# A change to a kernel

A Trainium2 kernel in raw Bass. Each change is traced through the code before it is run; then its result is given, and at the end why.

## The inputs

From the reference program:

~~~python
D_MODEL = 2048
BATCH = 1
SEQ = 512
DEPTH = 1
CHUNK = 64
N_MEM = 256
RMS_EPS = 1e-5
NEG_INF = -1e30
A_HEAD_DIM = 64
A_WIDTH = D_MODEL // 4
A_HEADS = A_WIDTH // A_HEAD_DIM
A_PREV_CHUNKS = 8
A_MAX_REL = 128
B_HEAD_DIM = 64
B_WIDTH = D_MODEL // 2
B_HEADS = B_WIDTH // B_HEAD_DIM
B_LORA_W = 64
B_LORA_A = 64
B_LORA_V = 32
B_LORA_G = 160
B_GN_EPS = 64e-5
C_HEAD_DIM = 64
C_WIDTH = D_MODEL // 4
C_HEADS = C_WIDTH // C_HEAD_DIM
C_KV_HEADS = 2
C_KV_WIDTH = C_KV_HEADS * C_HEAD_DIM
C_WINDOW = 128
C_PREV_CHUNKS = C_WINDOW // CHUNK - 1
T5_BUCKETS = 32
T5_MAX_DIST = 128
MIX_WIDTH = A_WIDTH + B_WIDTH + C_WIDTH
X_HEADS = 4
X_HEAD_DIM = 128
X_WIDTH = X_HEADS * X_HEAD_DIM
D_FF = 4 * D_MODEL
B_SHIFT_SIZES = (B_WIDTH, B_WIDTH, B_WIDTH, B_LORA_W, B_LORA_A, B_LORA_G)
B_SHIFT_WIDTH = sum(B_SHIFT_SIZES)
B_SHIFT_SPLITS = [int(i) for i in np.cumsum(B_SHIFT_SIZES)[:-1]]
B_OFF = 3 * A_WIDTH
C_OFF = B_OFF + B_SHIFT_WIDTH
~~~

The reference program's inputs, by name, type and shape:

~~~text
x: float32 [1, 512, 2048]
mem: float32 [1, 256, 2048]
norm_mix: float32 [1, 2048]
w_in: float32 [1, 2048, 5664]
w_vres_down: float32 [0, 2048, 32]
w_out: float32 [1, 2048, 2048]
a_rel_bias: float32 [1, 257, 8]
rwkv_mu: float32 [1, 3360]
rwkv_mu_vres: float32 [0, 32]
rwkv_w0: float32 [1, 1024]
rwkv_w_up: float32 [1, 64, 1024]
rwkv_a0: float32 [1, 1024]
rwkv_a_up: float32 [1, 64, 1024]
rwkv_v0: float32 [0, 1024]
rwkv_v_up: float32 [0, 32, 1024]
rwkv_g_up: float32 [1, 160, 1024]
rwkv_k_k: float32 [1, 1024]
rwkv_k_a: float32 [1, 1024]
rwkv_r_k: float32 [1, 16, 64]
rwkv_ln_w: float32 [1, 1024]
rwkv_ln_b: float32 [1, 1024]
c_sinks: float32 [1, 8]
t5_bias: float32 [32, 8]
norm_x: float32 [1, 2048]
norm_mem: float32 [1, 2048]
x_wq: float32 [1, 2048, 512]
x_wk: float32 [1, 2048, 512]
x_wv: float32 [1, 2048, 512]
x_wo: float32 [1, 512, 2048]
norm_mlp: float32 [1, 2048]
mlp_w1: float32 [1, 2048, 8192]
mlp_w2: float32 [1, 8192, 2048]
norm_final: float32 [2048]
~~~

## The kernel

This version passes the check below. Parts that the changes do not touch are left out, as marked.

~~~python
from contextlib import ExitStack
import numpy as np
import concourse.bass as bass
from concourse import mybir
F32 = mybir.dt.float32
F32R = mybir.dt.float32r
ALU = mybir.AluOpType
ACT = mybir.ActivationFunctionType
P = 128
SEQ, D, N_MEM, D_FF = 512, 2048, 256, 8192
TT = SEQ // P
KT = D // P
L = 64
NC = SEQ // L
# ... lines 15 to 27 left out
G_XK, G_XV = G_IN, G_IN + 1
G_WR, G_WA = G_IN + 2, G_IN + 4
G_XQ, G_XO, G_MLP = G_IN + 6, G_IN + 7, G_IN + 8
MLP_CHUNKS = 8
G_ALL = G_MLP + 4 * MLP_CHUNKS
FT = D_FF // MLP_CHUNKS // P
RMS_EPS, GN_EPS = 1e-5, 64e-5
# ... lines 35 to 41 stand in the diff
LEVELS = [2, 4, 8, 16, 32]
def hybrid_layer(nc, x, mem, gains, w_lora, w_pairs, w_rest, pair_prm, fin_prm, gup_tail, lora_mu,
                 a_line, c_line, sinks, norm_final, out):
    top = ExitStack()
    with top:
        def alloc(stack):
            return lambda name, shape, dt=F32: stack.enter_context(nc.sbuf_tensor(name, shape, dt))
        def sem(name):
            return top.enter_context(nc.semaphore(name))
        sb = alloc(top)
        act_hi = sb("act_hi", [P, KT, SEQ], F32R)
        act_lo = sb("act_lo", [P, KT, SEQ], F32R)
# ... lines 54 to 56 left out
        ident = sb("ident", [P, P])
        gain = sb("gain", [P, 4, KT])
        diag = sb("diag", [P, TT, P])
        ssq = sb("ssq", [P, TT, 4])
        tiny = sb("tiny", [P, 1])
        rms = sb("rms", [P, 8])
        ps = top.enter_context(nc.psum_tensor("ps", [P, 8, 512], F32))
# ... lines 64 to 67 left out
        x_mix = s1("x_mix", [P, TT, D])
# ... lines 69 to 106 left out
        qk = s4("qk", [P, 2, 2, SEQ])
        bias = s4("bias", [P, 2, A_KEYS])
        vt = s4("vt", [P, TT, 640])
        att_p = s4("att_p", [P, 4, A_KEYS])
        att_pT = s4("att_pT", [P, 2, A_KEYS])
        att_c = s4("att_c", [P, 4, 4])
        sink = s4("sink", [P, 8])
# ... lines 114 to 137 left out
        x_in = [sem(f"x_in{t}") for t in range(TT)]
# ... lines 139 to 141 left out
        HALF = (slice(0, L), slice(L, P))
        def chunks(buf):
            return buf[:, :].rearrange("p (c t) -> p c t", c=NC)
        def bank(b):
            return ps[:, b, :]
        def falling(v):
            return v[:, ::-1]
        def over_chunks(m):
            return m.rearrange("p (o t) -> p o t", o=1).to_broadcast([P, NC, L])
        def col(buf, i):
            return buf[:, i:i + 1]
        def width_of(kind):
            return 2 * {"lora": LORA_W, "pair": PAIR_W, "rest": REST_W}[kind]
# ... lines 155 to 166 left out
                return g - G_A, C_TILES // 3 + g - G_A
            return None, None
        S_XK, S_XV, S_WR, S_WA, S_XQ, S_XO, S_MLP = 0, 1, 2, 6, 10, 11, 15
        RWKV_KT = list(range(4, 12))
        ATT_KT = [0, 1, 2, 3, 12, 13, 14, 15]
# ... lines 172 to 179 stand in the diff
            return 3 + kt % 5
        def a_window(i):
            return 0, P * (i + 1)
# ... lines 183 to 190 stand in the diff
            def unit(n_wait, slot, dst_w, src):
                if n_wait is not None:
                    sp.wait_ge(s["w_split"], n_wait)
                sp.dma_start(w_raw[:, slot, 0:dst_w], src).then_inc(w_landed[slot], 16)
            for t in range(TT):
# ... lines 196 to 206 left out
            for t in range(TT):
                sp.wait_ge(s["out_ready"], t + 1)
                sp.dma_start(out[t * P:(t + 1) * P, :], h[:, t, :]).then_inc(s["out_stored"], 16)
            sp.wait_ge(s["out_stored"], 16 * TT)
        @block.gpsimd
        def _(pool):
            steps = [0]
            def step(ins):
                steps[0] += 1
                ins.then_inc(s["pool_step"], 1)
                pool.wait_ge(s["pool_step"], steps[0])
            pool.dma_start(gain[:, :, :], gains).then_inc(s["gain_in"], 16)
            step(nc.gpsimd.memset(ident[:, :], 0.0))
            step(nc.gpsimd.affine_select(out=ident[:, :], in_=ident[:, :], compare_op=ALU.not_equal, fill=1.0,
                                         base=0, pattern=[[-1, P]], channel_multiplier=1))
            pool.sem_inc(s["zeroed"], 1)
            pool.wait_ge(s["tr_mm"], KT)
# ... lines 224 to 266 left out
            for g in range(G_C, G_IN):
# ... lines 268 to 271 left out
                if fin:
                    pool.wait_ge(s["rstd_ready"], f + 1)
                    step(nc.gpsimd.tensor_tensor(yc[:, :], yc[:, :], ysq[:, :], ALU.mult))
                    pool.wait_ge(s["fprm_in"], 32 * (f + 1))
                    step(nc.gpsimd.tensor_scalar(yc[:, :], yc[:, :], col(fprm, 0), col(fprm, 1), ALU.mult, ALU.add))
                    step(nc.gpsimd.tensor_tensor(yc[:, :], yc[:, :], bonv[f % 3][:, :], ALU.add))
                    pool.wait_ge(s["gate_ev"], f + 1)
                    nc.gpsimd.tensor_tensor(yc[:, :], yc[:, :], gs[:, :], ALU.mult).then_inc(s["y_fin"], 1)
# ... lines 280 to 284 left out
                if g == G_IN - 1:
# ... lines 286 to 289 left out
                    for i, t in enumerate((8, A_TILES + 5)):
                        pool.dma_start(att_pT[:, i, :], scr_qkv[t // 3, t % 3]).then_inc(s["v_in"], 16)
                b, _ = qkv_block(g)
                if b is not None and g < G_IN - 1:
                    pool.wait_ge(s["in_evac"], 3 * (g + 1))
                    for m in range(3):
                        pool.dma_start(scr_qkv[b, m], pad[m][:, 1:1 + SEQ]).then_inc(s["qkv_stored"], 16)
            pool.dma_start(sink[:, :], sinks.to_broadcast([P, 8])).then_inc(s["sink_in"], 16)
# ... lines 298 to 304 stand in the diff
                    n = 2 * t + half
                    line, w = (a_line, A_KEYS) if t < 4 else (c_line, C_KEYS)
                    head = n if t < 4 else (t - 4) + 4 * half
                    if n == 1:
                        for f in range(PAIRS):
                            pool.dma_start(y_in[:, f, :], scr_y[f]).then_inc(s["y_landed"], 16)
                    if n == 5:
                        pool.wait_ge(s["y_lo"], PAIRS)
# ... lines 313 to 327 stand in the diff
            pool.wait_ge(s["w_split"], UNITS * G_ALL)
            pool.dma_start(gain_out, norm_final.to_broadcast([P, D])).then_inc(s["gout_in"], 16)
        @block.scalar
        def _(act):
            def copy(dst, src, scale=1.0):
                return nc.scalar.activation(dst, src, ACT.Copy, scale=scale)
            def hi(slot, landed, dst, used):
# ... lines 335 to 337 left out
                copy(dst, w_raw[:, slot, 0:dst.shape[-1]]).then_inc(s["w_hi_done"], 1)
# ... lines 339 to 344 left out
            def square_sum(t, j, src, junk):
                nc.scalar.activation(junk, src, ACT.Square, accum_out=ssq[:, t, j:j + 1])
                act.drain()
# ... lines 348 to 351 left out
            def load_tables(func):
                nc.scalar.activation(tiny[:, :], ident[:, 0:1], func)
                act.drain()
            def set_squares(sidx, nb):
                for t in range(TT):
                    act.wait_ge(s["bank_evac"], 4 * sidx + t + 1)
                    square_sum(t, nb, h[:, t, nb * 512:(nb + 1) * 512], relu_t[:, t % 2, :])
            def normed_hi(k, kt, b, gidx, dst, n):
                act.wait_ge(s["tr_mm"], KT * k + kt + 1)
                copy(dst[:, kt, :], ps[:, b, 0:n], scale=gain[:, gidx, kt:kt + 1]).then_inc(s["norm_hi"], 1)
# ... lines 362 to 375 left out
            def position(p, g):
# ... lines 377 to 385 left out
                if p == 0 and elem:
                    act.wait_ge(s["small_prm"], q + 1)
                    act.wait_ge(s["zw_mm"], q + 1)
                    nc.scalar.activation(sg[:, :], bank(4), ACT.Tanh, scale=0.5,
                                         bias=col(prm2, HALF_W0)).then_inc(s["zw_ev"], 1)
                    act.wait_ge(s["za_mm"], q + 1)
                    nc.scalar.activation(aa[:, :], bank(5), ACT.Tanh, scale=0.5,
                                         bias=col(prm2, HALF_A0)).then_inc(s["za_ev"], 1)
                if p == 2 and elem:
                    act.wait_ge(s["shifted"], q + 1)
                    nc.scalar.activation(pad[0][:, 1:1 + SEQ], kk_[:, :], ACT.Square,
                                         scale=col(prm, K_K)).then_inc(s["sq_k"], 1)
# ... lines 398 to 402 left out
                if p == 3 and elem:
                    act.wait_ge(s["vtok_mm"], q + 1)
                    copy(v_tok[par][:, :], bank(3)).then_inc(s["vtok_ev"], 1)
                if p == 4 and elem:
                    act.wait_ge(s["cum_ready"], q + 1)
                    nc.scalar.activation(g_pad[:, :, 1:1 + L], chunks(cs), ACT.Exp, scale=-LOGW).then_inc(s["g_ready"], 1)
                    nc.scalar.activation(g_inv[:, :], cs[:, :], ACT.Exp, scale=LOGW).then_inc(s["g_ready"], 1)
                if p == 5 and fin:
                    act.wait_ge(s["gate_mm"], f + 1)
                    copy(gs[:, :], bank(5)).then_inc(s["gate_ev"], 1)
# ... lines 413 to 420 left out
                if p == 9 and elem:
                    act.wait_ge(s["ktok_mm"], q + 1)
                    copy(k_tok[par][:, :], bank(3)).then_inc(s["ktok_ev"], 1)
                if p == 13 and elem:
                    act.wait_ge(s["btok_mm"], q + 1)
                    copy(b_tok[par][:, :], bank(3)).then_inc(s["btok_ev"], 1)
            for g in range(G_IN):
                _, (c, chain), (f, fin) = stages(g)
                if fin:
                    act.wait_ge(s["y_mm"], f + 1)
                    copy(yb[:, :], bank(7)).then_inc(s["y_ev"], 1)
                for u in range(UNITS):
# ... lines 433 to 435 left out
                    if g == 1 and u == 0:
                        act.wait_ge(s["lora_shift"], 1)
                        nc.scalar.activation(lora[0:L, 0, :], lora[0:L, 0, :], ACT.Tanh).then_inc(s["lora_act"], 1)
                        nc.scalar.activation(lora[:, 1:3, :], lora[:, 1:3, :], ACT.Tanh, scale=0.5).then_inc(s["lora_act"], 1)
                    if chain:
                        act.wait_ge(s["z_mm"], NC * c + u + 1)
                        copy(z_s[:, :], ps[:, 6, 0:L]).then_inc(s["z_ev"], 1)
                    position(3 * u, g)
                    if chain:
                        act.wait_ge(s["u_mm"], NC * c + u + 1)
                        copy(u_s[:, :], ps[:, 6, L:2 * L]).then_inc(s["u_ev"], 1)
# ... lines 447 to 450 left out
                elif g == 1:
                    act.wait_ge(s["lora_shift"], 1)
                elif qkv_block(g - 1)[0] is not None:
                    act.wait_ge(s["qkv_stored"], 48 * (qkv_block(g - 1)[1] + 1))
                else:
                    act.wait_ge(s["bon_ev"], g - G_PAIR)
                b, _ = qkv_block(g)
                act.wait_ge(s["w_used"], UNITS * (g + 1))
                for m in range(3):
# ... lines 460 to 489 stand in the diff
                    v = UNITS * (g - G_XK) + u
                    hi_next(g, u)
                    if v < TT:
                        act.wait_ge(s["vt_mm"], v + 1)
                        copy(vt[:, v, :], ps[:, 6:8, :].rearrange("p a b -> p (a b)")[:, 0:640]).then_inc(s["vt_ev"], 1)
                    if 4 <= v < 4 + PAIRS:
                        act.wait_ge(s["y_landed"], 16 * PAIRS)
                        copy(act_hi[:, v, :], y_in[:, v - 4, :]).then_inc(s["y_hi"], 1)
                    for st in att_steps(v) if g < G_WA else ():
                        att_step(st)
                    if g >= G_WA and u % 4 == 0 and v > UNITS * (G_WA - G_XK):
                        nb = (v - UNITS * (G_WA - G_XK)) // 4 - 1
                        set_squares(S_WA + nb, nb)
# ... lines 503 to 505 left out
            load_tables(ACT.Exp)
            for u in range(UNITS):
                hi_next(G_XQ, u)
            for kb in range(2):
                act.wait_ge(s["xvt_mm"], kb + 1)
                copy(xv_tok[:, kb, :], bank(6)).then_inc(s["xvt_ev"], 1)
            for st in range(16 + 3):
                n = st
                if n < 16:
# ... lines 515 to 517 left out
                    nc.scalar.activation(x_p[:, n % 4, :], x_s[:, n % 2, :], ACT.Exp, bias=x_c[:, n % 4, 1:2],
                                         accum_out=x_c[:, n % 4, 2:3]).then_inc(s["xp_exp"], 1)
                n = st - 2
                if 0 <= n < 16:
# ... lines 522 to 524 left out
                    copy(x_pT[:, n % 2, :], ps[:, 2 + n % 2, 0:N_MEM]).then_inc(s["xpT_ev"], 1)
                n = st - 3
                if n >= 0 and n % 4 == 3:
                    act.wait_ge(s["xo_mm"], n + 1)
                    copy(mid_hi[:, n // 4, :], bank(4 + (n // 4) % 2)).then_inc(s["xo_hi"], 1)
# ... lines 530 to 545 left out
            def mlp_chunk(c, last):
                g0 = G_MLP + 4 * c
                for b in range(4):
                    for u in range(UNITS):
# ... lines 550 to 552 left out
                        if last and b >= 2 and u % 4 == 0 and 4 * (b - 2) + u:
                            nb = 2 * (b - 2) + u // 4 - 1
# ... lines 555 to 562 left out
        def _(dve):
# ... lines 564 to 574 left out
            def square_sum(t, j, src, junk):
                V.tensor_tensor_reduce(out=junk, in0=src, in1=src, scale=1.0, scalar=0.0,
                                       op0=ALU.mult, op1=ALU.add, accum_out=ssq[:, t, j:j + 1])
                dve.drain()
            def inverse_rms(k, tiles, parts):
                dve.wait_ge(s["ssq_act"], k + 1)
                V.tensor_reduce(rms[:, 0:tiles], ssq[:, 0:tiles, 0:parts], axis=mybir.AxisListType.X, op=ALU.add)
                dve.drain()
                V.tensor_scalar(rms[:, 0:tiles], rms[:, 0:tiles], 1.0 / D, RMS_EPS, ALU.mult, ALU.add).then_inc(s["ms_ready"], 1)
                dve.wait_ge(s["rms_sqrt"], k + 1)
                V.reciprocal(rms[:, 0:tiles], rms[:, 4:4 + tiles])
                dve.drain()
            def diagonals(tiles):
                for t in range(tiles):
                    V.tensor_scalar(diag[:, t, :], ident[:, :], rms[:, t:t + 1], None, ALU.mult).then_inc(s["diag_ready"], 1)
            def normed_lo(k, kt, b, gidx, dst_hi, dst_lo, n):
                dve.wait_ge(s["norm_hi"], KT * k + kt + 1)
                V.scalar_tensor_tensor(dst_lo[:, kt, :], ps[:, b, 0:n], gain[:, gidx, kt:kt + 1],
                                       dst_hi[:, kt, :].bitcast(F32), ALU.mult, ALU.subtract).then_inc(s["norm_lo"], 1)
# ... lines 594 to 613 left out
            def position(p, g):
# ... lines 615 to 625 left out
                if p == 0 and elem:
                    dve.wait_ge(s["prm_in"], 16 * (q + 1))
                    V.tensor_scalar(prm2[:, 0:2], prm[:, W0:W0 + 2], 0.5, None, ALU.mult)
                    V.tensor_scalar(prm2[:, 2:3], ka_col, -1.0, 1.0, ALU.mult, ALU.add).then_inc(s["small_prm"], 1)
# ... lines 630 to 632 left out
                if p == 1 and elem:
                    dve.drain()
# ... lines 635 to 648 left out
                if p == 3 and elem:
                    dve.drain()
                    V.tensor_tensor_scan(cs[:, :], rm[:, :], sg[:, :], 0.0, ALU.mult, ALU.add).then_inc(s["cum_ready"], 1)
# ... lines 652 to 655 left out
                if p == 5 and fin:
                    dve.wait_ge(s["var_mm"], f + 1)
                    V.tensor_scalar(ysq[:, :], bank(3), GN_EPS, None, ALU.add).then_inc(s["var_eps"], 1)
                if p == 5 and elem:
                    dve.drain()
                    V.tensor_tensor(kp[:, :], kp[:, :], kk_[:, :], ALU.mult)
                if p == 6 and elem:
                    dve.drain()
                    V.scalar_tensor_tensor(T1, rr[:, :], rk_col, kp[:, :], ALU.mult, ALU.mult).then_inc(s["bon_in"], 1)
                if p == 6 and elem:
                    dve.wait_ge(s["g_ready"], 2 * (q + 1))
                    V.tensor_tensor(kk_dec[:, :], kp[:, :], g_inv[:, :], ALU.mult).then_inc(s["kt_ready"], 1)
# ... lines 668 to 672 left out
                if p == 8 and elem:
                    V.reciprocal(T2[:, SEQ // 2:], T2[:, SEQ // 2:])
                    dve.drain()
                    V.scalar_tensor_tensor(kkn[:, :], kk_[:, :], kk_col, T2, ALU.mult, ALU.mult)
                if p == 8 and elem:
                    dve.drain()
                    V.scalar_tensor_tensor(chunks(aT[par]), chunks(kkn), -1.0, g_pad[:, :, 0:L],
                                           ALU.mult, ALU.mult).then_inc(s["ab_ready"], 1)
                if p == 9 and elem:
                    V.tensor_tensor(aa[:, :], aa[:, :], kkn[:, :], ALU.mult)
                if p == 10 and elem:
                    dve.drain()
                    V.tensor_tensor(aa[:, :], aa[:, :], g_inv[:, :], ALU.mult).then_inc(s["bt_ready"], 1)
                if p == 10 and elem:
# ... lines 687 to 689 left out
                    V.tensor_tensor(bonv[q % 3][:, :], bank(5), vv[:, :], ALU.mult).then_inc(s["bon_ev"], 1)
# ... lines 691 to 700 left out
                if p == 13 and elem:
                    dve.drain()
                    V.tensor_tensor(chunks(inv), chunks(m_ab), over_chunks(mk_1[:, :]), ALU.mult)
                    V.tensor_tensor(chunks(invT[par]), chunks(m_abT), over_chunks(mk_1T[:, :]), ALU.mult)
                    dve.drain()
                    V.tensor_tensor(chunks(inv), chunks(inv), over_chunks(eye2[:, :]), ALU.add)
                    V.tensor_tensor(chunks(invT[par]), chunks(invT[par]), over_chunks(eye2[:, :]),
                                    ALU.add).then_inc(s["inv_init"], 1)
                if p == 13 and fin:
                    dve.wait_ge(s["var_sqrt"], f + 1)
                    V.reciprocal(ysq[:, :], ysq[:, :]).then_inc(s["rstd_ready"], 1)
# ... lines 712 to 718 left out
                if p >= 15 and p % 2 == 1 and elem:
                    lv = (p - 15) // 2
                    if lv < LV - 1:
                        dve.wait_ge(s["x_mm"], (LV - 1) * q + lv + 1)
                        V.tensor_tensor(inv[:, :], inv[:, :], bank(5), ALU.add).then_inc(s["x_ev"], 1)
                    dve.wait_ge(s["xT_mm"], LV * q + lv + 1)
                    V.tensor_tensor(invT[par][:, :], invT[par][:, :], bank(3), ALU.add).then_inc(s["xT_ev"], 1)
            for g in range(G_IN):
                _, (c, chain), _ = stages(g)
                for u in range(UNITS):
# ... lines 729 to 731 left out
                    if g == 1 and u == 0:
# ... lines 733 to 736 left out
                        dve.drain()
                        for i in range(3):
                            last = V.scalar_tensor_tensor(lora[:, i, :], lora[:, i, :], col(lmu, i),
                                                          pad[i][:, 1:1 + SEQ], ALU.mult, ALU.add)
                        last.then_inc(s["lora_shift"], 1)
                    if g == 1 and u == 1:
                        dve.wait_ge(s["lora_act"], 2)
                        V.tensor_scalar(lora[:, 1:3, :], lora[:, 1:3, :], 0.5, 0.5, ALU.mult,
                                        ALU.add).then_inc(s["lora_act"], 1)
                    if chain and u:
                        dve.drain()
                        V.tensor_scalar(st_g[:, :], st_s[:, u % 2, :], g_last[:, c % 2, u:u + 1], None, ALU.mult)
                    for third in range(3):
                        if chain and third == 2 and u < NC - 1:
                            dve.wait_ge(s["s_mm"], (NC - 1) * c + u + 1)
                            dst, gl = st_s[:, (u + 1) % 2, :], g_last[:, c % 2, u:u + 1]
                            if u == 0:
                                V.tensor_scalar(dst, ps[:, 6, 2 * L:3 * L], gl, None, ALU.mult).then_inc(s["s_ev"], 1)
                            else:
                                dve.drain()
                                V.scalar_tensor_tensor(dst, ps[:, 6, 2 * L:3 * L], gl, st_g[:, :],
# ... lines 758 to 798 stand in the diff
                                    ALU.subtract).then_inc(s["o_lo"], 1)
            def add_set(units, par, nb):
                dve.wait_ge(s["w_used"], units)
                for t in range(TT):
                    dst = h[:, t, nb * 512:(nb + 1) * 512]
                    V.tensor_tensor(dst, dst, bank(4 * par + t), ALU.add).then_inc(s["bank_evac"], 1)
            def copy_set(units, sidx, dst, n, scale=1.0):
                dve.wait_ge(s["w_used"], units)
                for m in range(4):
                    V.tensor_scalar(dst[:, m, :], ps[:, 4 * (sidx % 2) + m, 0:n], scale, None,
                                    ALU.mult).then_inc(s["bank_evac"], 1)
            dve.wait_ge(s["sink_in"], 16)
            for g in range(G_XK, G_XQ):
                for u in range(UNITS):
# ... lines 813 to 818 left out
                    for st in att_steps(v) if g < G_WA else ():
                        att_step(st)
                    if g < G_WR and u == UNITS - 1:
                        copy_set(UNITS * (g + 1), 0, (xk_t, xv_t)[g - G_XK], N_MEM)
                    if g == G_WR and u == 3:
                        dve.wait_ge(s["h_in"], 16 * TT)
                    if g >= G_WR and u % 4 == 3:
                        nb = (v - UNITS * 2) // 4 % 4
                        add_set(UNITS * g + u + 1, nb % 2 if g >= G_WA else 0, nb)
            dve.drain()
# ... lines 829 to 833 left out
            for st in range(16 + 3):
                n = st
                if n < 16:
# ... lines 837 to 839 left out
                    V.tensor_tensor_reduce(out=x_s[:, n % 2, :], in0=ps[:, n % 2, 0:N_MEM], in1=x_zero[:, :],
                                           scale=1.0, scalar=-3e38, op0=ALU.add, op1=ALU.max,
                                           accum_out=x_c[:, n % 4, 0:1]).then_inc(s["xs_max"], 1)
                    dve.wait_ge(s["xs_max"], n + 1)
                    V.tensor_scalar(x_c[:, n % 4, 1:2], x_c[:, n % 4, 0:1], -1.0, None, ALU.mult).then_inc(s["xs_neg"], 1)
                n = st - 1
                if 0 <= n < 16:
                    dve.wait_ge(s["xp_exp"], n + 1)
                    V.reciprocal(x_c[:, n % 4, 0:1], x_c[:, n % 4, 2:3])
                    dve.drain()
                    V.tensor_scalar(x_p[:, n % 4, :], x_p[:, n % 4, :], x_c[:, n % 4, 0:1], None,
                                    ALU.mult).then_inc(s["xp_ready"], 1)
# ... lines 852 to 860 left out
            dve.drain()
            norm(3, 4, 3, act_hi, act_lo, SEQ)
            def square_tiles(c, j, tiles):
                for m in tiles:
                    r = m % 2
                    dve.wait_ge(s["relu_done"], 8 * c + 4 * j + m + 1)
                    V.scalar_tensor_tensor(sq_t[:, r, :], bank(4 * ((S_MLP + j) % 2) + m), 0.0, relu_t[:, r, :],
                                           ALU.max, ALU.mult).then_inc(s["bank_evac"], 1)
# ... lines 869 to 872 left out
            def mlp_chunk(c, last):
                g0 = G_MLP + 4 * c
                for b in range(4):
                    for u in range(UNITS):
# ... lines 877 to 879 left out
                        if b >= 2 and u % 4 == 3:
                            nb = 2 * (b - 2) + u // 4
# ... lines 882 to 885 left out
            dve.drain()
            inverse_rms(4, TT, 4)
            dve.wait_ge(s["gout_in"], 16)
            for t in range(TT):
                V.scalar_tensor_tensor(h[:, t, :], h[:, t, :], rms[:, t:t + 1], gain_out,
                                       ALU.mult, ALU.mult).then_inc(s["out_ready"], 1)
        @block.tensor
        def _(pe):
            mm = nc.tensor.matmul
# ... lines 895 to 898 left out
            def turned(k, kt, b, src, tiles):
# ... lines 900 to 902 left out
                last.then_inc(s["tr_mm"], 1)
            def norm(k, src, tiles):
                pe.wait_ge(s["diag_ready"], [0, TT, TT + 2, 2 * TT + 2][k] + tiles)
                for kt in range(KT):
                    if kt >= 8:
                        pe.wait_ge(s["norm_lo"], KT * k + kt - 7)
                    turned(k, kt, kt % 8, src, tiles)
                pe.wait_ge(s["norm_lo"], KT * (k + 1))
# ... lines 911 to 925 left out
            def position(p, g):
# ... lines 927 to 936 left out
                if p == 0 and elem:
# ... lines 938 to 943 left out
                    mm(bank(5), prm[L:P, N_PRM:], lora[L:P, 0, :], start=True, stop=True).then_inc(s["za_mm"], 1)
                if p == 1 and fin:
                    pe.wait_ge(s["y_ev"], f + 1)
                    pe.wait_ge(s["xT_ev"], LV * min(q, PAIRS))
                    mm(bank(3), mean2[:, :], yb[:, :], start=True, stop=True).then_inc(s["mean_mm"], 1)
# ... lines 949 to 955 left out
                if p == 4 and elem:
                    pe.wait_ge(s["sq_k"], q + 1)
                    pe.wait_ge(s["zw_ev"], q + 1)
                    mm(bank(4), ones2[:, :], T1, start=True, stop=True).then_inc(s["ss_mm"], 1)
                if p == 5 and fin:
# ... lines 961 to 964 left out
                    mm(bank(3), mean2[:, :], ysq[:, :], start=True, stop=True).then_inc(s["var_mm"], 1)
                    pe.wait_ge(s["fprm_in"], 32 * (f + 1))
                    mm(bank(5), fprm[:, 2:2 + P], lora[:, 1, :], start=True, stop=False)
                    mm(bank(5), gup2[96:P, :], lora[96:P, 2, :], start=False, stop=True).then_inc(s["gate_mm"], 1)
                if p == 8 and elem:
# ... lines 970 to 973 left out
                    mm(bank(5), ones2[:, :], T1, start=True, stop=True).then_inc(s["bon_mm"], 1)
# ... lines 975 to 1023 left out
            def chain_u(c, u):
# ... lines 1025 to 1028 left out
                both(ps[:, 6, L:2 * L], invT[par][:, part(u)], z_s, True, True).then_inc(s["u_mm"], 1)
            def chain_sy(c, u):
                par = c % 2
                pe.wait_ge(s["u_ev"], NC * c + u + 1)
                if u < NC - 1:
                    both(ps[:, 6, 2 * L:3 * L], b_tok[par][:, part(u)], u_s, True, False)
                    both(ps[:, 6, 2 * L:3 * L], k_tok[par][:, part(u)], v_tok[par][:, part(u)], False, True).then_inc(s["s_mm"], 1)
# ... lines 1036 to 1044 left out
            for g in range(G_IN):
                _, (c, chain), _ = stages(g)
                cols = (0, P, 160) if g == 0 else (0, P, 2 * P)
                for u in range(UNITS):
# ... lines 1049 to 1052 left out
                    for third in range(3):
# ... lines 1054 to 1060 left out
                        for k, m in combos[2 * third:2 * third + 2]:
# ... lines 1062 to 1065 left out
                            last = split_mm(bank(m), wh[:, k, cs_], wl[:, k, cs_], act_hi[:, kt, :], act_lo[:, kt, :],
                                            kt == 0, kt == KT - 1)
                    last.then_inc(s["w_used"], 1)
            v_src = [att_pT[:, 0, :]] + [pad[i][:, 1:1 + SEQ] for i in range(3)] + [att_pT[:, 1, :]]
            def v_tiles(kb):
                if kb:
                    pe.wait_ge(s["vt_ev"], kb)
                for ft in range(5):
# ... lines 1074 to 1114 stand in the diff
                wl = rest_slot(w_lo, u).rearrange("p (c n) -> p c n", c=2)
                for k, kt in enumerate(kts):
                    for m in range(4):
                        if side is not None:
                            side(4 * k + m)
# ... lines 1120 to 1123 left out
                        if stationary == "w":
                            last = split_mm(ps[:, 4 * par + m, 0:cols], wh[:, k, mp], wl[:, k, mp],
# ... lines 1126 to 1130 left out
            pe.wait_ge(s["norm_lo"], 2 * KT)
# ... lines 1132 to 1134 left out
            for g in range(G_XK, G_XQ):
                for u in range(UNITS):
                    v = UNITS * (g - G_XK) + u
                    todo = att_steps(v) if g < G_WA else []
                    def side(i):
                        if v == 0 and i < 3:
# ... lines 1141 to 1149 stand in the diff
                                  S_XK if g == G_XV else None, side)
                        continue
                    kts = RWKV_KT if g < G_WA else ATT_KT
                    nb = (v - 2 * UNITS) // 4 % 4
                    sidx = (S_WR if g < G_WA else S_WA) + nb
                    if g == G_WR and u == 0:
                        pe.wait_ge(s["y_lo"], PAIRS)
                    if g == G_WA and u == 0:
                        pe.wait_ge(s["o_lo"], 8)
                    reused = sidx - 1 if sidx <= S_WA else None if sidx == S_WA + 1 else sidx - 2
                    k0 = 2 * (u % 4)
                    rest_unit(n, u, "a", act_hi, act_lo, kts[k0:k0 + 2], 512, nb % 2 if g >= G_WA else 0, kts[0], kts[-1],
                              reused, side)
            norm(2, h, TT)
            for u in range(UNITS):
                rest_unit(UNITS * G_XQ + u, u, "w", act_hi, act_lo, (2 * u, 2 * u + 1), SEQ, S_XQ % 2, 0, KT - 1, S_XQ - 2)
            for kb in range(2):
                if kb:
                    pe.wait_ge(s["xvt_ev"], kb)
                for t in range(4):
                    last = nc.tensor.transpose(ps[:, 6, t * P:(t + 1) * P], xv_t[:, t, kb * P:(kb + 1) * P], ident[:, :])
# ... lines 1171 to 1173 left out
            for st in range(16 + 3):
                n = st
                if n < 16:
                    if n >= 2:
                        pe.wait_ge(s["xs_max"], n - 1)
                    mm(ps[:, n % 2, 0:N_MEM], xq_t[:, n // 4, (n % 4) * P:(n % 4 + 1) * P], xk_t[:, n // 4, :],
# ... lines 1180 to 1200 left out
            for u in range(UNITS):
                nb, k0 = u // 2, 2 * (u % 2)
                rest_unit(UNITS * G_XO + u, u, "a", mid_hi, mid_lo, (k0, k0 + 1), 512, (S_XO + nb) % 2, 0, 3, S_XO + nb - 2)
            norm(3, h, TT)
            def mlp_chunk(c):
# ... lines 1206 to 1210 left out
                for v in range(2 * UNITS):
                    nb, k0 = v // 4, 2 * (v % 4)
# ... lines 1213 to 1280 left out
~~~

## The check

Each version is built for the chip and then run in the instruction-level simulator with its race detector on. The run must end, and the outputs must be finite and agree with the reference within bounds. A version can fail by a data race, a semaphore race, a deadlock, NaN or inf, wrong values, a read of memory that it has not written, or a refusal by the build. The simulator fills memory that was never written with NaN and refuses most reads of bytes that still belong to an earlier tile. The race detector takes semaphore waits and drains, with what follows from them, as order. Queue order serves between TensorE's matmuls and transposes, except in the row-tile case below; on another engine it does not order a compute instruction's write after an earlier compute instruction's read, whatever the distance. It also counts as data races, when nothing orders them, two engines on one PSUM bank and 32-partition quadrant, reads included; two matmuls from different row tiles of one tiling mode into one bank and quadrant; and two Pool instructions in which different Q7 cores both read or both write the same 16 partitions, the cores being counted from each operand's start partition. A wait on an engine's compute instruction covers its earlier compute instructions. Most reads of SBUF or PSUM bytes last written under another tensor's name are refused, padding included.

## Change 1, to the kernel above

~~~diff
--- before.py
+++ after.py
@@ -35,7 +35,7 @@
 LOGW = float(np.exp(-0.5))
 MASKED = -1e30
 A_KEYS, C_KEYS = 512, 256
-N_UNITS_ATT = 64
+ATT_PAIRS = 32
 X_SCALE = 128.0 ** -0.5
 MU_R, MU_K, MU_V, W0, A0, K_K, K_A, R_K, N_PRM = range(9)
 HALF_W0, HALF_A0, ONE_MINUS_KA = range(3)
@@ -172,8 +172,8 @@
         def att_steps(v):
             if v < 4:
                 return []
-            steps_ = [2 * (v - 4) + i for i in range(2)] if v < 16 else [24 + 3 * (v - 16) + i for i in range(3)]
-            return [st for st in steps_ if st < N_UNITS_ATT + 3]
+            steps_ = [v - 4] if v < 16 else [2 * v - 20, 2 * v - 19] if v < 21 else [v + 1]
+            return [st for st in steps_ if st <= ATT_PAIRS]
         def mem_tiles(p, g):
             return range(2 * (p - 13), 2 * (p - 12)) if g == G_IN - 1 and 13 <= p < 21 else ()
         def mem_bank(kt):
@@ -183,8 +183,12 @@
         def c_window(i):
             return (0, P) if i == 0 else (P * (i - 1), 2 * P)
         def unit_of(n):
-            t, half, i = n // 8, (n // 4) % 2, n % 4
-            return (("A", t, half, i) + a_window(i)) if n < 32 else (("C", t, half, i) + c_window(i))
+            t, i = n // 4, n % 4
+            return (("A", t, i) + a_window(i)) if t < 4 else (("C", t, i) + c_window(i))
+        def bias_of(hd):
+            return bias[:, hd % 3, :] if hd % 3 < 2 else diag[:, :, :].rearrange("p t n -> p (t n)")
+        def slot_of(n, half):
+            return 2 * (n % 2) + half
         block = top.enter_context(nc.Block())
         @block.sync
         def _(sp):
@@ -298,7 +302,7 @@
             for t in range(8):
                 qt, kt = (t, 4 + t) if t < 4 else (A_TILES + t - 4, A_TILES + 4)
                 if t >= 2:
-                    pool.wait_ge(s["sc_mm"], 8 * (t - 1))
+                    pool.wait_ge(s["sc_mm"], 4 * (t - 1))
                 pool.dma_start(qk[:, t % 2, 0, :], scr_qkv[qt // 3, qt % 3]).then_inc(s["qk_in"], 16)
                 pool.dma_start(qk[:, t % 2, 1, :], scr_qkv[kt // 3, kt % 3]).then_inc(s["qk_in"], 16)
                 for half in range(2):
@@ -313,15 +317,17 @@
                         pool.wait_ge(s["tr_mm"], 2 * KT)
                         for i in range(TT):
                             pool.dma_start(h[:, i, :], x[i * P:(i + 1) * P, :]).then_inc(s["h_in"], 16)
-                    if n >= 2:
-                        pool.wait_ge(s["sc_max"], 4 * (n - 1))
+                    if n == 2:
+                        pool.wait_ge(s["tr_mm"], 2 * KT)
+                    if n >= 3:
+                        pool.wait_ge(s["sc_max"], 2 * (4 * ((n - 3) // 2) + 3) + (n - 3) % 2 + 1)
                     hankel = bass.AP(line.tensor, line[head, 0:1].offset, [[1, P], [1, w]])
-                    pool.dma_start(bias[:, n % 2, 0:w], hankel).then_inc(s["bias_in"], 16)
+                    pool.dma_start(bias_of(n)[:, 0:w], hankel).then_inc(s["bias_in"], 16)
                     pool.wait_ge(s["bias_in"], 16 * (n + 1))
-                    step(nc.gpsimd.memset(bias[0:L, n % 2, 0:L], MASKED))
+                    step(nc.gpsimd.memset(bias_of(n)[0:L, 0:L], MASKED))
                     if t >= 4:
-                        step(nc.gpsimd.memset(bias[0:L, n % 2, w - L:w], MASKED))
-                        step(nc.gpsimd.memset(bias[L:P, n % 2, P:w], MASKED))
+                        step(nc.gpsimd.memset(bias_of(n)[0:L, w - L:w], MASKED))
+                        step(nc.gpsimd.memset(bias_of(n)[L:P, P:w], MASKED))
                     pool.sem_inc(s["bias_ready"], 1)
             pool.wait_ge(s["o_lo"], 8)
             nc.gpsimd.memset(x_zero[:, :], 0.0).then_inc(s["zeroed"], 1)
@@ -460,30 +466,32 @@
                     is_q = b is not None and (3 * b + m < 4 or A_TILES <= 3 * b + m < A_TILES + 4)
                     copy(pad[m][:, 1:1 + SEQ], bank(m), scale=0.125 if is_q else 1.0).then_inc(s["in_evac"], 1)
             hi(0, UNITS * G_IN // RAW + 1, rest_slot(w_hi, 0), UNITS * G_IN)
+            def att_turned(n, half):
+                keys = unit_of(n)[4]
+                act.wait_ge(s["pT_mm"], 2 * n + half + 1)
+                if n:
+                    act.wait_ge(s["o_mm"], n)
+                copy(att_pT[:, half, 0:keys], ps[:, 6, 0:keys]).then_inc(s["pT_ev"], 1)
+            def att_exp(n, half):
+                kind, t, i, key0, keys = unit_of(n)
+                j = slot_of(n, half)
+                act.wait_ge(s["sc_neg"], 2 * n + half + 1)
+                if kind == "C":
+                    head = (t - 4) + 4 * half
+                    nc.scalar.activation(att_c[:, j, 3:4], sink[:, head:head + 1], ACT.Exp, bias=att_c[:, j, 1:2])
+                nc.scalar.activation(att_p[:, j, 0:keys], att_p[:, j, 0:keys], ACT.Exp, bias=att_c[:, j, 1:2],
+                                     accum_out=att_c[:, j, 2:3]).then_inc(s["p_exp"], 1)
             def att_step(st):
-                n = st - 2
-                if 0 <= n < N_UNITS_ATT:
-                    keys = unit_of(n)[5]
-                    act.wait_ge(s["pT_mm"], n + 1)
-                    if n >= 2:
-                        act.wait_ge(s["o_mm"], n - 1)
-                    copy(att_pT[:, n % 2, 0:keys], ps[:, 6, 0:keys]).then_inc(s["pT_ev"], 1)
-                n = st - 3
-                if n >= 0 and n % 8 == 7:
-                    t = n // 8
+                for half in range(2):
+                    if st:
+                        att_turned(st - 1, half)
+                    if st < ATT_PAIRS:
+                        att_exp(st, half)
+                n = st - 1
+                if n >= 0 and n % 4 == 3:
+                    t = n // 4
                     act.wait_ge(s["o_mm"], n + 1)
                     copy(act_hi[:, t if t < 4 else t + 8, :], bank(7)).then_inc(s["o_hi"], 1)
-                n = st
-                if n < N_UNITS_ATT:
-                    kind, t, half, i, key0, keys = unit_of(n)
-                    act.wait_ge(s["sc_neg"], n + 1)
-                    if kind == "C":
-                        head = (t - 4) + 4 * half
-                        nc.scalar.activation(att_c[:, n % 4, 3:4], sink[:, head:head + 1], ACT.Exp,
-                                             bias=att_c[:, n % 4, 1:2])
-                    nc.scalar.activation(att_p[:, n % 4, 0:keys], att_p[:, n % 4, 0:keys], ACT.Exp,
-                                         bias=att_c[:, n % 4, 1:2],
-                                         accum_out=att_c[:, n % 4, 2:3]).then_inc(s["p_exp"], 1)
             act.wait_ge(s["sink_in"], 16)
             for g in range(G_XK, G_XQ):
                 for u in range(UNITS):
@@ -758,41 +766,43 @@
                                                        ALU.mult, ALU.add).then_inc(s["s_ev"], 1)
                         position(3 * u + third, g)
             lo(UNITS * G_IN, 0, rest_slot(w_lo, 0), rest_slot(w_hi, 0))
+            def att_divide(n, half):
+                kind, keys, j = unit_of(n)[0], unit_of(n)[4], slot_of(n, half)
+                dve.wait_ge(s["p_exp"], 2 * n + half + 1)
+                if kind == "C":
+                    V.tensor_tensor(att_c[:, j, 2:3], att_c[:, j, 2:3], att_c[:, j, 3:4], ALU.add)
+                    dve.drain()
+                V.reciprocal(att_c[:, j, 0:1], att_c[:, j, 2:3])
+                dve.drain()
+                V.tensor_scalar(att_p[:, j, 0:keys], att_p[:, j, 0:keys], att_c[:, j, 0:1], None,
+                                ALU.mult).then_inc(s["p_ready"], 1)
+            def att_max(n, half):
+                kind, t, i, key0, keys = unit_of(n)
+                j, hd = slot_of(n, half), 2 * t + half
+                dve.wait_ge(s["sc_mm"], n + 1)
+                dve.wait_ge(s["bias_ready"], hd + 1)
+                if n >= 2:
+                    dve.wait_ge(s["pT_mm"], 2 * (n - 2) + half + 1)
+                V.tensor_tensor_reduce(out=att_p[:, j, 0:keys], in0=ps[:, 4 + half, 0:keys],
+                                       in1=falling(bias_of(hd)[:, 0:keys]), scale=1.0, scalar=-3e38,
+                                       op0=ALU.add, op1=ALU.max, accum_out=att_c[:, j, 0:1]).then_inc(s["sc_max"], 1)
+                dve.wait_ge(s["sc_max"], 2 * n + half + 1)
+                if kind == "C":
+                    head = (t - 4) + 4 * half
+                    V.tensor_scalar(att_c[:, j, 1:2], att_c[:, j, 0:1], sink[:, head:head + 1], -1.0,
+                                    ALU.max, ALU.mult).then_inc(s["sc_neg"], 1)
+                else:
+                    V.tensor_scalar(att_c[:, j, 1:2], att_c[:, j, 0:1], -1.0, None, ALU.mult).then_inc(s["sc_neg"], 1)
             def att_step(st):
+                if st:
+                    for half in range(2):
+                        att_divide(st - 1, half)
+                if st < ATT_PAIRS:
+                    for half in range(2):
+                        att_max(st, half)
                 n = st - 1
-                if 0 <= n < N_UNITS_ATT:
-                    kind, keys = unit_of(n)[0], unit_of(n)[5]
-                    dve.wait_ge(s["p_exp"], n + 1)
-                    if kind == "C":
-                        V.tensor_tensor(att_c[:, n % 4, 2:3], att_c[:, n % 4, 2:3], att_c[:, n % 4, 3:4], ALU.add)
-                        dve.drain()
-                    V.reciprocal(att_c[:, n % 4, 0:1], att_c[:, n % 4, 2:3])
-                    dve.drain()
-                    V.tensor_scalar(att_p[:, n % 4, 0:keys], att_p[:, n % 4, 0:keys], att_c[:, n % 4, 0:1], None,
-                                    ALU.mult).then_inc(s["p_ready"], 1)
-                n = st
-                if n < N_UNITS_ATT:
-                    kind, t, half, i, key0, keys = unit_of(n)
-                    hd = n // 4
-                    dve.wait_ge(s["sc_mm"], n + 1)
-                    dve.wait_ge(s["bias_ready"], hd + 1)
-                    if n >= 4:
-                        dve.wait_ge(s["pT_mm"], n - 3)
-                    V.tensor_tensor_reduce(out=att_p[:, n % 4, 0:keys], in0=ps[:, 4 + n % 2, 0:keys],
-                                           in1=falling(bias[:, hd % 2, 0:keys]), scale=1.0, scalar=-3e38,
-                                           op0=ALU.add, op1=ALU.max,
-                                           accum_out=att_c[:, n % 4, 0:1]).then_inc(s["sc_max"], 1)
-                    dve.wait_ge(s["sc_max"], n + 1)
-                    if kind == "C":
-                        head = (t - 4) + 4 * half
-                        V.tensor_scalar(att_c[:, n % 4, 1:2], att_c[:, n % 4, 0:1], sink[:, head:head + 1], -1.0,
-                                        ALU.max, ALU.mult).then_inc(s["sc_neg"], 1)
-                    else:
-                        V.tensor_scalar(att_c[:, n % 4, 1:2], att_c[:, n % 4, 0:1], -1.0, None,
-                                        ALU.mult).then_inc(s["sc_neg"], 1)
-                n = st - 3
-                if n >= 0 and n % 8 == 7:
-                    t = n // 8
+                if n >= 0 and n % 4 == 3:
+                    t = n // 4
                     mt = t if t < 4 else t + 8
                     dve.wait_ge(s["o_hi"], t + 1)
                     V.tensor_tensor(act_lo[:, mt, :], bank(7), act_hi[:, mt, :].bitcast(F32),
@@ -1074,41 +1084,46 @@
                     dst = ps[:, 6:8, :].rearrange("p a b -> p (a b)")[:, ft * P:(ft + 1) * P]
                     last = nc.tensor.transpose(dst, v_src[ft][:, kb * P:(kb + 1) * P], ident[:, :])
                 last.then_inc(s["vt_mm"], 1)
-            def att_step(st):
-                n = st
-                if n < N_UNITS_ATT:
-                    kind, t, half, i, key0, keys = unit_of(n)
-                    if n == 0:
-                        pe.wait_ge(s["vt_ev"], TT)
-                    if n % 8 == 0:
-                        pe.wait_ge(s["qk_in"], 32 * (t + 1))
-                    if n >= 2:
-                        pe.wait_ge(s["sc_max"], n - 1)
-                    hf = HALF[half]
-                    mm(ps[:, 4 + n % 2, 0:keys], qk[hf, t % 2, 0, i * P:(i + 1) * P], qk[hf, t % 2, 1, key0:key0 + keys],
-                       start=True, stop=True).then_inc(s["sc_mm"], 1)
-                n = st - 2
-                if 0 <= n < N_UNITS_ATT:
-                    keys = unit_of(n)[5]
-                    pe.wait_ge(s["p_ready"], n + 1)
-                    if n:
-                        pe.wait_ge(s["pT_ev"], n)
-                    for b in range(keys // P):
-                        last = nc.tensor.transpose(ps[:, 6, b * P:(b + 1) * P],
-                                                   att_p[:, n % 4, b * P:(b + 1) * P], ident[:, :])
-                    last.then_inc(s["pT_mm"], 1)
-                n = st - 3
-                if n >= 0:
-                    kind, t, half, i, key0, keys = unit_of(n)
-                    pe.wait_ge(s["pT_ev"], n + 1)
-                    if n % 8 == 0 and t:
-                        pe.wait_ge(s["o_lo"], t)
-                    v0 = t * P + half * L if kind == "A" else 512 + half * L
-                    nb = keys // P
-                    for b in range(nb):
-                        last = mm(ps[HALF[half], 7, i * P:(i + 1) * P], vt[:, key0 // P + b, v0:v0 + L],
-                                  att_pT[:, n % 2, b * P:(b + 1) * P], start=b == 0, stop=b == nb - 1)
-                    last.then_inc(s["o_mm"], 1)
+            def att_scores(n):
+                kind, t, i, key0, keys = unit_of(n)
+                if n == 0:
+                    pe.wait_ge(s["vt_ev"], TT)
+                if n % 4 == 0:
+                    pe.wait_ge(s["qk_in"], 32 * (t + 1))
+                if n:
+                    pe.wait_ge(s["sc_max"], 2 * n)
+                for half, hf in enumerate(HALF):
+                    last = mm(ps[:, 4 + half, 0:keys], qk[hf, t % 2, 0, i * P:(i + 1) * P],
+                              qk[hf, t % 2, 1, key0:key0 + keys], start=True, stop=True)
+                last.then_inc(s["sc_mm"], 1)
+            def att_turn(n, half):
+                keys = unit_of(n)[4]
+                pe.wait_ge(s["p_ready"], 2 * n + half + 1)
+                if 2 * n + half:
+                    pe.wait_ge(s["pT_ev"], 2 * n + half)
+                for b in range(keys // P):
+                    last = nc.tensor.transpose(ps[:, 6, b * P:(b + 1) * P],
+                                               att_p[:, slot_of(n, half), b * P:(b + 1) * P], ident[:, :])
+                last.then_inc(s["pT_mm"], 1)
+            def att_out(n):
+                kind, t, i, key0, keys = unit_of(n)
+                pe.wait_ge(s["pT_ev"], 2 * n + 2)
+                if n % 4 == 0 and t:
+                    pe.wait_ge(s["o_lo"], t)
+                nb = keys // P
+                for b in range(nb):
+                    for half, hf in enumerate(HALF):
+                        v0 = t * P + half * L if kind == "A" else 512 + half * L
+                        last = mm(ps[hf, 7, i * P:(i + 1) * P], vt[:, key0 // P + b, v0:v0 + L],
+                                  att_pT[:, half, b * P:(b + 1) * P], start=b == 0, stop=b == nb - 1)
+                last.then_inc(s["o_mm"], 1)
+            def att_part(st, part_):
+                if part_ == 0 and st < ATT_PAIRS:
+                    att_scores(st)
+                elif part_ in (1, 2) and st:
+                    att_turn(st - 1, part_ - 1)
+                elif part_ == 3 and st:
+                    att_out(st - 1)
             def rest_unit(n, u, stationary, a_hi, a_lo, kts, cols, par, first, last_kt, reused, side=None):
                 pe.wait_ge(s["w_split"], n + 1)
                 wh = rest_slot(w_hi, u).rearrange("p (c n) -> p c n", c=2)
@@ -1141,9 +1156,10 @@
                             pe.wait_ge(s["in_evac"], 3 * (G_IN - 1) + i + 1)
                         if v < TT and i == 4:
                             v_tiles(v)
-                        for j, st in enumerate(todo):
-                            if i == (8 * j + 4) // len(todo):
-                                att_step(st)
+                        if len(todo) == 1 and i % 2 == 1:
+                            att_part(todo[0], i // 2)
+                        elif len(todo) == 2:
+                            att_part(todo[i // 4], i % 4)
                     n = UNITS * g + u
                     if g < G_WR:
                         rest_unit(n, u, "w", mem_hi, mem_lo, (2 * u, 2 * u + 1), N_MEM, 0, 0, KT - 1,
~~~

### Trace

1. The diff, hunk by hunk.
   - `N_UNITS_ATT = 64` becomes `ATT_PAIRS = 32`.
   - `att_steps` is rescheduled.
   - `unit_of` returns five fields. `bias_of` adds a third bias slot in `diag`. `slot_of` picks the `att_p`/`att_c` slot.
   - Pool: new waits on `sc_mm` for `qk`, and on `tr_mm`/`sc_max` for bias. The memsets go through `bias_of`.
   - Scalar: `att_turned`, `att_exp` (`att_pT`, bank 6, `p_exp`, `pT_ev`), and `o_hi` from bank 7.
   - Vector: `att_divide`, `att_max` (banks 4 and 5), and `o_lo`.
   - Tensor: `att_scores`, `att_turn`, `att_out`, `att_part` (banks 4 to 7).
   - `side` spreads the parts over i = 0..7.

2. Schedule. v = 4..15 gives 0..11. v = 16 gives 12, 13; v = 20 gives 20, 21; v = 21 gives 22; v = 31 gives 32. Steps 0..32 each occur once. With eight units per group (16 k-tiles, two per unit), `g < G_WA` ends at v = 31, so step 32 is reached. `side` receives `4 * k + m` = 0..7. One step uses i = 1, 3, 5, 7 for parts 0..3; two steps use i = 0..3 and 4..7. The counts fit.

3. Indices. For n = 0, `unit_of` gives ("A", 0, 0, 0, 128). For n = 31 it gives ("C", 7, 3, 256, 256). Every caller takes `[4]` as keys or unpacks five. `slot_of` yields 0..3, inside the four slots. `diag` viewed as `p (t n)` is 512 wide, equal to `A_KEYS`, and is F32 like `bias`. All its accessors (DMA, Pool memset, VectorE) may use SBUF.

4. Is `diag` free when head 2 is loaded? The diagonals of the first two norms are read by TensorE in `turned`, whose last instruction increments `tr_mm`. At n = 2 Pool does `pool.wait_ge(s["tr_mm"], 2 * KT)`, covering both norms and the VectorE writes they waited for. The later norm 2 rewrites `diag` on VectorE. The last slot-2 head is 14, loaded before `bias_ready` reaches 15, which VectorE has waited for. VectorE's own reads of it come before the printed `dve.drain()` that follows the G_XK..G_XQ loop. No uncovered access.

5. Bias reuse. At n = 3 the wait is 2·3 + 0 + 1 = 7: unit 3, half 0, the last use of head 0. At n = 4 it is 8: head 1's last use. At n = 15 the previous tenant is head 12, t = 6, half 0: 2·27 + 1 = 55, unit 27 half 0. `sc_max` is raised only by VectorE, in the order half 0, half 1. Each wait is exact.

6. `qk` reuse. t = 2 waits for `sc_mm` 4, meaning pairs 0..3 of tile 0. The increment is on the half 1 matmul, and the half 0 matmul is earlier on TensorE. Correct.

7. Can the Pool loop starve VectorE? For t = 2, n = 5 requires `y_lo` = PAIRS (8). Head 5 is now first needed by pair 8 at v = 12, where the old code needed it at v = 14. ScalarE makes `y_hi` at v = 4..11. The VectorE half is in lines left out; a `y_lo` at the same v would reach 8 by v = 11. Steps up to 7, at v = 11, need heads 0..3 only, which ask for no `y_lo`. n = 4 waits on `sc_max` 8, met at step 3. For general t, the loads need only tiles t − 2 and t − 1, so no printed cycle exists. `y_landed` DMAs are issued at n = 1, before any wait.

8. Cross-engine order within step st.
   - TensorE: scores(st) waits `sc_max` 2·st, i.e. both halves of st − 1.
   - VectorE: divide(st − 1) waits `p_exp` 2·st, made by ScalarE in the previous step. max(st) waits `sc_mm` and, from n = 2, the transpose of n − 2, which TensorE issued in the previous step.
   - ScalarE: turned(st − 1, 0) waits a transpose needing only `p_ready`. exp(st, 0) waits `sc_neg`, after max(st, 0), which needs nothing from ScalarE beyond step st − 1. turned(st − 1, 1) follows, and TensorE's second transpose waits only for `pT_ev` from the first copy and for `p_ready`.
   - out(st − 1) needs both copies. At st = 4, ScalarE waits `o_mm` 4, then VectorE waits `o_hi` 1; pair 4's output, issued in step 5, waits `o_lo` 1.

   At st = 32 there are no scores and the chain ends with `o_lo` 8. No loop is found.

9. PSUM conflicts. The score matmuls use rows 0..63 and 64..127, different row tiles, but write banks 4 and 5 respectively: `ps[:, 4 + half, ...]`. The next pair waits for both VectorE reads. Bank 6: the transpose of half 1 waits `pT_ev` 2n + 1, and that of pair n + 1 waits 2n + 2, so ScalarE is never reading while TensorE writes. Bank 7: ScalarE reads after `o_mm`, VectorE after `o_hi`, TensorE restarts after `o_lo`. The interleaved output groups lie in partitions 0..63 and 64..127 with full-row contraction. The Trainium skill's PSUM page says `first_mm` clears bits per bank and written quadrant, so each start leaves the other half's open sum alone. Earlier tenants of banks 6 and 7 are covered by `vt_ev` TT at n = 0; the mem norm's banks 3..7 by `norm_lo` 2·KT.

10. `att_pT`, now one slot per half. For n = 1, the copy of half 0 waits `o_mm` 1, after all of out(0). For n = 0 its earlier readers are the v transposes, earlier on TensorE than the transpose behind `pT_mm`. out(n) waits `pT_ev` 2n + 2. Ordered both ways.

11. `att_p` and `att_c`. max(2, 0) rewrites slot 0 after `pT_mm` 1, the transpose of pair 0 half 0. That follows `p_ready`, hence the divide's reads and the ScalarE exponentials. For max(3, 1) the wait is 2·1 + 1 + 1 = 4. The sink exponential precedes the `p_exp` activation on ScalarE, so `p_exp` covers column 3. On VectorE, the max-to-negate dependence has its `sc_max` wait 2n + half + 1, and the reciprocal has drains on both sides. Column 0's overwrite by the reciprocal follows `p_exp`, which follows `sc_neg`. Closed.

12. Values. Head is 2t + half for A and (t − 4) + 4·half for C, matching the Hankel line, sink and `v0`. `act_hi` tiles 0..3 and 12..15 are written once. The first is written slightly earlier (v = 8), but the groups from G_XK up to, not including, G_WA read other tiles or `mem_hi`.

13. Forecast: no printed line yields a fault. The riskiest new access is the Pool DMA into `diag`, closed by the `tr_mm` wait at 2·KT and by the later `sc_max` counts. The main uncertainty is the unprinted position of `y_lo` in VectorE's loop. A pass is expected.

Verdict before the run: it passes the check (chance of passing: 82 in 100).

### Result

The version passed the check. It also gave the right result on a Trainium2 chip.

## Why change 1 passed

A near version failed with a data race:

~~~text
RaceCondition: Single-core race (core 0)
WRITE(diag) without proper synchronization with prior op READ(diag) which is PE instruction #6069, but this WRITE is only synchronized with PE instructions through #5920. The current op is SDMA packets on SWDGE queue 0 (qPoolDynamic) engines 0,1,2,3,4,5,6,7,8,9,10,11,12,13,14,15 (#68 on engine 0).
Prior Instruction I-12831 :  PE Matmult wait:S[norm_lo]>=26 out=[dt.float32@ps_set+3584:[[4096, 128], [1, 128]]] in=[dt.float32@diag_set:[[512, 128], [1, 128]], dt.float32@h_set+1792:[[8192, 128], [1, 128]]] start_tensor_calc=True stop_tensor_calc=True tile_size=(128, 128) tile_position=(0, 0) 
[cut]
~~~

From that version to this one:

~~~diff
--- before.py
+++ after.py
@@ -318,4 +318,6 @@
                         for i in range(TT):
                             pool.dma_start(h[:, i, :], x[i * P:(i + 1) * P, :]).then_inc(s["h_in"], 16)
+                    if n == 2:
+                        pool.wait_ge(s["tr_mm"], 2 * KT)
                     if n >= 3:
                         pool.wait_ge(s["sc_max"], 2 * (4 * ((n - 3) // 2) + 3) + (n - 3) % 2 + 1)
~~~

The fragile place is the third bias slot. For `hd % 3 == 2`, `bias_of` returns `diag`, and TensorE reads that tensor as a matmul operand in the earlier norms. Head 2 is its first bias tenant. The `sc_max` reuse waits begin only at `n >= 3`, so they cannot protect that load.

The line that does is `if n == 2: pool.wait_ge(s["tr_mm"], 2 * KT)`, placed before the `hankel` DMA. With `KT` 16, `tr_mm` at 32 means both early norms have finished their matmuls.

The near version lacks exactly this wait. Its message names the pair: an SWDGE write of `diag` against TensorE instruction #6069, with order only through #5920. Beside `diag` that matmul reads `h_set+1792`, which is 14·128, and its output is at `ps_set+3584`, which is bank 7. Since `mem_bank` gives 3 + 14 % 5 = 7, this is k-tile 14 of the mem norm (likely, as that norm's own lines are left out). The same `tr_mm` wait at `n == 5` came too late for head 2.

The rule comes from the message: the write must be synchronized with the prior read. Later slot-2 loads, n = 5, 8, 11 and 14, are held by `sc_max`. The simulator pass and the separate chip result agree here; the near version on a chip is not run.

The trace in hindsight. Step 4 decided it: it asked whether `diag` was free at head 2 and closed that with the `tr_mm` wait, the very line the near version lacks.

Step 7, "before any wait", is false: n = 0 first executes `pool.wait_ge(s["bias_in"], 16 * (n + 1))`, that is 16.

Step 8, "needing only `p_ready`", is false for pairs after 0: `att_turn(n, 0)` also waits `pT_ev` 2n, which the previous step's copies supply, so no cycle follows.

Step 11, "drains on both sides", is false for kind A: the drain before the reciprocal is under `kind == "C"`; kind A relies on `p_exp`.

Steps 4, 7 and 9 leaned partly on left-out lines. The result settles the doubt over the position of `y_lo`: no deadlock occurred.

To carry over. When a rotation of buffers borrows a tensor from an earlier phase, check the first load into it for a wait on that phase's last reader, because the rotation's own reuse waits start only with the second tenant.
